# A change to a kernel

A Trainium2 kernel in raw Bass. Each change is traced through the code before it is run; then its result is given, and at the end why.

## The inputs

From the reference program:

~~~python
D_MODEL = 1024
BATCH = 1
SEQ = 256
DEPTH = 2
RW_HEADS = 8
RW_HEAD_DIM = 64
RW_WIDTH = RW_HEADS * RW_HEAD_DIM
RW_DECAY_LORA = 64
RW_AAA_LORA = 64
RW_GATE_LORA = 128
RW_MV_LORA = 32
RW_GN_EPS = 64e-5
SSM_HEADS = 8
SSM_HEAD_DIM = 64
SSM_INNER = SSM_HEADS * SSM_HEAD_DIM
SSM_GROUPS = 2
SSM_STATE = 128
SSM_CONV = 4
SSM_CHUNK = 128
SSM_CONV_DIM = SSM_INNER + 2 * SSM_GROUPS * SSM_STATE
SSM_NORM_GROUP = SSM_INNER // SSM_GROUPS
RET_HEADS = 8
RET_HEAD_DIM = 64
RET_WIDTH = RET_HEADS * RET_HEAD_DIM
RET_CHUNK = 128
ROPE_BASE = 10000.0
N_BRANCH = 3
BRANCH_WIDTH = 512
D_FF = 2816
N_EXPERTS = 8
TOP_K = 2
D_FF_EXPERT = 3584
N_DENSE = (DEPTH + 1) // 2
N_MOE = DEPTH // 2
RMS_EPS = 1e-6
RW_COLS = 3 * RW_WIDTH + RW_DECAY_LORA + RW_AAA_LORA + RW_GATE_LORA
SSM_COLS = SSM_INNER + SSM_CONV_DIM + SSM_HEADS
RET_COLS = 4 * RET_WIDTH
GATE_COLS = N_BRANCH * D_MODEL
IN_COLS = RW_COLS + SSM_COLS + RET_COLS + GATE_COLS
~~~

The reference program's inputs, by name, type and shape:

~~~text
x: float32 [1, 256, 1024]
norm1_w: float32 [2, 1024]
w_in: float32 [2, 1024, 8456]
rw_mu: float32 [2, 1792]
rw_w_up: float32 [2, 64, 512]
rw_w0: float32 [2, 512]
rw_a_up: float32 [2, 64, 512]
rw_a0: float32 [2, 512]
rw_g_up: float32 [2, 128, 512]
rw_k_k: float32 [2, 512]
rw_k_a: float32 [2, 512]
rw_r_k: float32 [2, 8, 64]
rw_gn_w: float32 [2, 512]
rw_gn_b: float32 [2, 512]
rw_v_down: float32 [1, 512, 32]
rw_v_up: float32 [1, 32, 512]
rw_v0: float32 [1, 512]
ssm_conv_w: float32 [2, 1024, 4]
ssm_conv_b: float32 [2, 1024]
ssm_dt_bias: float32 [2, 8]
ssm_a_log: float32 [2, 8]
ssm_d: float32 [2, 8]
ssm_norm_w: float32 [2, 512]
w_branch: float32 [2, 3, 512, 1024]
w_out: float32 [2, 1024, 1024]
norm2_w: float32 [2, 1024]
ffn_wg: float32 [1, 1024, 2816]
ffn_wu: float32 [1, 1024, 2816]
ffn_wd: float32 [1, 2816, 1024]
moe_router: float32 [1, 1024, 8]
moe_wg: float32 [1, 8, 1024, 3584]
moe_wu: float32 [1, 8, 1024, 3584]
moe_wd: float32 [1, 8, 3584, 1024]
final_norm_w: float32 [1024]
~~~

## The kernel

This version passes the check below. Parts that the changes do not touch are left out, as marked.

~~~python
from contextlib import ExitStack
import numpy as np
import concourse.bass as bass
from concourse import mybir
ALU = mybir.AluOpType
ACT = mybir.ActivationFunctionType
AX = mybir.AxisListType
F32 = mybir.dt.float32
F32R = mybir.dt.float32r
I32 = mybir.dt.int32
U32 = mybir.dt.uint32
P = 128
T = 256
TT = T // P
D = 1024
KT = D // P
W = 512
CT = W // P
HEADS, DH = 8, 64
DEPTH = 2
# ... lines 21 to 51 left out
def moe_plan():
# ... lines 53 to 62 left out
    act[LAG - 1].append(("rows", 0))
    pe[5].append(("combine", 0))
    pe[7].append(("combine", 1))
    dve[7].append(("add", 0))
    dve[9].append(("add", 1))
    at = first(MOE_SEQ, "g", FCH - 1) + 1
    dve[at - 8].append(("onehot", 0))
    pe[at].append(("gather", 0))
    dve[at + 2].append(("scaled", 0))
    act[at + 3].append(("xhigh", 0))
    dve[at + 4].append(("xlow", 0))
# ... lines 74 to 83 stand in the diff
def offsets(table):
    at, out = 0, {}
    for name, n in table:
        out[name] = (at, n)
        at += n
    return out, at
CONST_AT, CONST_N = offsets(CONSTS)
COL_AT, COL_N = offsets(COLS)
ROW_AT, ROW_N = offsets(ROWS)
def constants():
    f = np.float32
# ... lines 95 to 99 left out
    c["ucent"] = -rate * np.concatenate([strict.astype(np.float64) - mid, incl.astype(np.float64) - mid], 1)
    c["mask4"] = np.concatenate([strict, incl, strict, incl], 1)
    c["ident"] = np.eye(P)
    merge = []
    for b in (1, 2, 4, 8, 16, 32, 64):
        merge.append((s // (2 * b) == t // (2 * b)) & (s % (2 * b) < b) & (t % (2 * b) >= b))
    c["merge"] = np.concatenate(merge, 1)
    c["rest"] = (s > t)
# ... lines 108 to 110 left out
    half = DH // 2
    inv = (np.float32(10000.0) ** (-np.arange(half, dtype=f) / f(half))).astype(f)
# ... lines 113 to 118 left out
    c["decay"] = np.concatenate(dec, 1)
    c["zeta"] = np.exp((P - 1 - s) * lg[None, :]) * DH ** -0.5
    c["xi"] = np.exp((s + 1.0) * lg[None, :])
    c["headsel"] = (s // DH == np.arange(2)[None, :])
    c["iota8"] = np.broadcast_to(np.arange(8), (P, 8))
    c["slot"] = np.broadcast_to(np.arange(P), (P, P))
    c["neghalf"] = np.full((P, 1), -0.5)
    return np.ascontiguousarray(np.concatenate([np.asarray(c[n], f) for n, _ in CONSTS], 1))
PER = dict(sumsq=2, rstd=1, xn=2, hT=4,
# ... lines 128 to 131 left out
           qraw=4, qcos=4, rot_used=4, qkT=4, rv=2, rgsig=2, rgate=2, scT=4, kz=1, kv_zero=1, kvbd=2,
           ry_used=2, rc_used=1, ret_ss=2, ret_rstd=2, yret=2,
           rw_raw=7, raw_zero=1, xm=14, xw_tanh=1, xg_sig=1, lwz=2, lw=2, gtok=2, a_sig=4, e1=4, e2=4,
# ... lines 135 to 137 left out
           gsig=12, brprod=12, merged=12, mT=4, xmix=4,
# ... lines 139 to 147 left out
def trunk(nc, t):
    ctx = ExitStack()
    with ctx:
# ... lines 151 to 153 left out
        def sem(name):
            name = SHARE[name][0] if name in SHARE else name
            if name not in sems:
                sems[name] = ctx.enter_context(nc.semaphore("s_" + name))
            return sems[name]
# ... lines 159 to 172 left out
        const = sb("const", CONST_N)
        pcol = sb("pcol", DEPTH * COL_N)
# ... lines 175 to 180 left out
        router = sb("router", KT * 8)[:, :].rearrange("p (k n) -> p k n", k=KT)
# ... lines 182 to 195 left out
        def cst(name, i=0, n=None):
            a, m = CONST_AT[name]
            n = m if n is None else n
            return const[:, a + i * n:a + i * n + n]
        def col(l, name, i, n=1):
            a = l * COL_N + COL_AT[name][0] + i
            return pcol[:, a:a + n]
# ... lines 203 to 312 left out
        where, turn, left = {}, {"G": 0, "A": 0}, {}
        base = {"G": 0, "A": 4}
        filled = [0] * 8
        def open_bank(pe, pool, name, sig, l, k):
            b = base[pool] + turn[pool] % 4
            turn[pool] += 1
            if b in left:
                need(pe, *left[b])
            left[b] = (sig, l, k)
            filled[b] += 1
            where[name] = (b, filled[b])
            return psum[b]
        def full(mm, name):
            mm.then_inc(sem(f"full{where[name][0]}"), 1)
# ... lines 327 to 330 left out
        slabs, spent_by = [], {}
        def use_slab(pe, key):
            n = len(slabs)
            slabs.append(key)
            pe.wait_ge(sem(f"slab{n % SLOTS}"), 16 * (n // SLOTS + 1))
            return slab[:, n % SLOTS, :]
# ... lines 337 to 350 left out
        def _(pe):
            mm, tr = nc.tensor.matmul, nc.tensor.transpose
            ident = cst("ident")
            def spent(n, name):
                spent_by[n] = (f"full{where[name][0]}", where[name][1])
            def norm(n):
                need(pe, "xn", n, 2)
                for j in range(4):
                    b = open_bank(pe, "G", ("xT", n, j), "hT", n, j + 1)
                    for i in range(2):
                        for tt in range(TT):
                            m = tr(b[:, i * T + tt * P:i * T + tt * P + P],
                                   xn[:, tt, (2 * j + i) * P:(2 * j + i + 1) * P], ident)
# ... lines 364 to 371 left out
            def token_tile(b, w, tt):
                for k in range(KT):
                    m = mm(b[:, :], hT[:, k, tt * P:(tt + 1) * P], w[:, k, :], start=k == 0, stop=k == KT - 1)
                return m
            def view(s, cols=W):
                return s[:, 0:KT * cols].rearrange("p (k n) -> p k n", k=KT)
            def pairs(l, key, jobs):
                w = view(use_slab(pe, key), 256 if len(jobs) == 1 else W)
                for n, (name, sig, k) in enumerate(jobs):
                    b = open_bank(pe, "G", name, sig, l, k)
                    full(channel_pair(b, w, 2 * P * n), name)
                spent(len(slabs) - 1, name)
            def tiles(l, key, names, sig, k0):
                w = view(use_slab(pe, key))
                for tt in range(TT):
                    b = open_bank(pe, "G", names[tt], sig, l, k0 + tt + 1)
                    full(token_tile(b, w, tt), names[tt])
                spent(len(slabs) - 1, names[-1])
            def turn_y(l, i, src, sig, k):
                per = 4 if i == 1 else 1
                k0 = {1: 0, 2: 8, 0: 10}[i]
                for tt in range(TT):
                    need(pe, sig, l, tt + 1)
                    b = open_bank(pe, "A", ("yT", l, i, tt), "yT", l, k0 + per * (tt + 1))
                    for c in range(CT):
                        m = tr(b[:, c * P:(c + 1) * P], src[:, tt, c * P:(c + 1) * P], ident)
                    full(m, ("yT", l, i, tt))
            def ssm(l):
                pe.wait_ge(sem("params"), PARAMS[l])
                b = open_bank(pe, "G", ("dt", l), "dt_raw", l, 1)
                for tt in range(TT):
                    for k in range(KT):
                        m = mm(b[:, 8 * tt:8 * tt + 8], hT[:, k, tt * P:(tt + 1) * P], wdt[:, k, :],
                               start=k == 0, stop=k == KT - 1)
                full(m, ("dt", l))
# ... lines 407 to 412 stand in the diff
                    m = mm(b[:, 8 * i:8 * i + 8], lhs, a_tok[:, 8 * tt:8 * tt + 8], start=True, stop=True)
                full(m, ("cs", l))
                need(pe, "a_bcast", l, 1)
                for tt in range(TT):
                    for g in range(2):
                        b = open_bank(pe, "A", ("seg", l, tt, g), "seg", l, 4 * (2 * tt + g + 1))
                        for h in range(4):
                            m = mm(b[:, h * P:(h + 1) * P], s_ab[:, 8 * tt + 4 * g + h, :], cst("mask4", 1, 128),
                                   start=True, stop=True)
                        full(m, ("seg", l, tt, g))
                tiles(l, ("z", l), [("z", l, tt) for tt in range(TT)], "zsilu", 0)
                need(pe, "xbcT", l, 8)
                for tt in range(TT):
                    b = open_bank(pe, "A", ("cb", l, tt), "cbm", l, tt + 1)
                    for g in range(2):
                        m = mm(b[:, g * P:(g + 1) * P], s_xbc[:, 4 + g, tt * P:(tt + 1) * P],
                               s_xbc[:, 6 + g, tt * P:(tt + 1) * P], start=True, stop=True)
                    full(m, ("cb", l, tt))
                for tt in range(TT):
                    b = open_bank(pe, "A", ("xst", l, tt), "xs_tok", l, tt + 1)
                    for c in range(CT):
                        m = tr(b[:, c * P:(c + 1) * P], s_xbc[:, c, tt * P:(tt + 1) * P], ident)
                    full(m, ("xst", l, tt))
                b = open_bank(pe, "A", ("bt", l), "b_tok", l, 1)
# ... lines 437 to 442 stand in the diff
                for g in range(2):
                    m = mm(b[:, g * T:(g + 1) * T], s_bt[:, g * P:(g + 1) * P], s_xdd[:, g * T:(g + 1) * T],
                           start=True, stop=True)
                full(m, ("st", l))
                for tt in range(TT):
                    need(pe, "gmat", l, 2 * tt + 2)
                    need(pe, "xdt", l, tt + 1)
                    b = open_bank(pe, "A", ("yd", l, tt), "yd_used", l, tt + 1)
                    for h in range(HEADS):
                        m = mm(b[:, h * DH:(h + 1) * DH], s_G[:, tt, h, :], s_xdt[:, tt, h * DH:(h + 1) * DH],
                               start=True, stop=True)
                    full(m, ("yd", l, tt))
                need(pe, "st_sb", l, 1)
                b = open_bank(pe, "A", ("yo", l), "yo_used", l, 1)
                for g in range(2):
# ... lines 458 to 467 stand in the diff
                    full(mm(b[:, :], cst("swap"), r_raw[:, 2 * j:2 * j + 2, :], start=True, stop=True), ("rot", l, j))
                tiles(l, ("rv", l), [("rv", l, tt) for tt in range(TT)], "rv", 0)
                tiles(l, ("rg", l), [("rg", l, tt) for tt in range(TT)], "rgate", 0)
                need(pe, "qkT", l, 4)
                for tt in range(TT):
                    for q in range(2):
                        b = open_bank(pe, "A", ("sc", l, tt, q), "scT", l, 2 * tt + q + 1)
                        for i in range(4):
                            m = mm(b[:, i * P:(i + 1) * P], r_qk[64 * q:64 * q + 64, 4 + i, tt * P:(tt + 1) * P],
                                   r_qk[64 * q:64 * q + 64, i, tt * P:(tt + 1) * P], start=True, stop=True)
                        full(m, ("sc", l, tt, q))
                b = open_bank(pe, "A", ("kt", l), "kz", l, 1)
                for c in range(CT):
                    m = tr(b[:, c * P:(c + 1) * P], r_qk[:, 4 + c, 0:P], ident)
                full(m, ("kt", l))
                need(pe, "kz", l, 1)
                need(pe, "rv", l, 2)
                b = open_bank(pe, "A", ("kv", l), "kvbd", l, 2)
                for c in range(CT):
                    m = mm(b[:, c * P:(c + 1) * P], r_kz[:, c * P:(c + 1) * P], r_v[:, 0, c * P:(c + 1) * P],
                           start=True, stop=True)
                full(m, ("kv", l))
                for tt in range(TT):
                    need(pe, "scT", l, 2 * tt + 2)
                    b = open_bank(pe, "A", ("ry", l, tt), "ry_used", l, tt + 1)
                    for h in range(HEADS):
# ... lines 494 to 510 stand in the diff
                    full(mm(b[:, :], w_xm[0:64, 12, tt * P:(tt + 1) * P], wa_up[0:64, :], start=True, stop=True),
                         ("lw", l, tt))
                for j in range(2):
                    b = open_bank(pe, "A", ("a", l, j), "a_sig", l, 2 * j + 2)
                    for i in range(2):
                        c = 2 * j + i
                        m = mm(b[:, i * T:(i + 1) * T], wa_up[64:128, c * P:(c + 1) * P], w_xm[64:128, 12, :],
                               start=True, stop=True)
                    full(m, ("a", l, j))
                need(pe, "xg_sig", l, 1)
# ... lines 521 to 529 left out
                for c in range(CT):
                    b = open_bank(pe, "A", ("cum", l, c), "e2", l, c + 1)
                    for tt in range(TT):
                        m = mm(b[:, tt * T:(tt + 1) * T], w_lw[:, tt, c * P:(c + 1) * P], cst("ucent"),
# ... lines 534 to 550 left out
                for tt in range(TT):
                    b = open_bank(pe, "A", ("vT", l, tt), "vtok", l, tt + 1)
                    for c in range(CT):
                        m = tr(b[:, c * P:(c + 1) * P], w_xm[:, 8 + c, tt * P:(tt + 1) * P], ident)
                    full(m, ("vT", l, tt))
                need(pe, "rk", l, 1)
                b = open_bank(pe, "A", ("bon", l), "bon", l, 1)
                for tt in range(TT):
                    for c in range(CT):
                        m = mm(b[:, 8 * tt + 2 * c:8 * tt + 2 * c + 2], w_sq[:, c, tt * P:(tt + 1) * P], cst("headsel"),
                               start=True, stop=True)
                full(m, ("bon", l))
                need(pe, "kb", l, 2)
                for i, src in enumerate((w_k, w_b)):
                    b = open_bank(pe, "A", ("kbt", l, i), "kb_tok", l, i + 1)
# ... lines 566 to 574 stand in the diff
                    c, p0 = h // 2, 64 * (h % 2)
                    b = open_bank(pe, "A", ("A", l, tt, h), "AT", l, 8 * tt + h + 1)
                    rhs = w_ar[p0:p0 + 64, c, tt, :, :]
                    mm(b[:, 0:256], w_b[p0:p0 + 64, c, tt * P:(tt + 1) * P], rhs, start=True, stop=True)
                    full(mm(b[:, 256:512], w_k[p0:p0 + 64, c, tt * P:(tt + 1) * P], rhs, start=True, stop=True),
                         ("A", l, tt, h))
                for g in range(2):
                    need(pe, "XTi", l, 2 * tt + g + 1)
                    b = open_bank(pe, "A", ("X0", l, tt, g), "Xi", l, 2 * tt + g + 1)
                    for i in range(4):
                        m = tr(b[:, i * P:(i + 1) * P], w_XT[:, 4 * g + i, :], ident)
# ... lines 586 to 620 left out
                        for h in (2 * c, 2 * c + 1):
                            for i, (lhs, rhs) in enumerate(terms):
                                m = mm(b[:, h * DH:(h + 1) * DH], lhs(h), rhs(h), start=(tt == 0 and i == 0),
                                       stop=i == len(terms) - 1, skip_group_check=True)
                    full(m, (name, l, tt))
                if tt:
                    need(pe, "Sbd", l, 2)
                heads_product("w", "w_tok", [(lambda h: w_AT[:, h, 2, :], lambda h: w_vt[:, tt, h * DH:(h + 1) * DH])], 0)
                need(pe, "w_tok", l, tt + 1)
                need(pe, "XTu", l, 12 * tt + 12)
                b = open_bank(pe, "A", ("u", l, tt), "u_tok", l, tt + 1)
# ... lines 632 to 637 stand in the diff
                if tt == 0:
                    need(pe, "kb_tok", l, 2)
                    b = open_bank(pe, "A", ("S", l), "Sbd", l, 2)
                    for c in range(CT):
                        s = slice(c * P, (c + 1) * P)
                        mm(b[:, s], w_kt[:, s], w_vt[:, 0, s], start=True, stop=False)
# ... lines 644 to 654 stand in the diff
                    need(pe, "yT", l, 12)
                    for half in range(2):
                        for tt in range(TT):
                            n += 1
                            b = open_bank(pe, "A", ("br", l, i, half, tt), "brprod", l, n)
                            for c in range(CT):
                                m = mm(b[:, :], yT[:, i, c, tt * P:(tt + 1) * P], w[:, c, half * W:(half + 1) * W],
                                       start=c == 0, stop=c == CT - 1)
                            full(m, ("br", l, i, half, tt))
                    spent(len(slabs) - 1, ("br", l, i, 1, 1))
                need(pe, "merged", l, 12)
                for j in range(4):
                    b = open_bank(pe, "G", ("mT", l, j), "mT", l, j + 1)
                    for i in range(2):
                        for tt in range(TT):
                            m = tr(b[:, i * T + tt * P:i * T + tt * P + P],
                                   xn[:, tt, (2 * j + i) * P:(2 * j + i + 1) * P], ident)
                    full(m, ("mT", l, j))
                need(pe, "mT", l, 4)
                for half in range(2):
                    tiles(l, ("out", l, half), [("out", l, half, tt) for tt in range(TT)], "xmix", 2 * half)
            def dense():
# ... lines 677 to 681 left out
                for n, (kind, ch, q) in enumerate(DENSE_SEQ):
                    if q == 0:
                        use_slab(pe, ("f" + kind, ch))
# ... lines 685 to 703 left out
                    else:
# ... lines 705 to 707 left out
                        for tt in range(TT):
                            for half in range(2):
                                out, ws = psum[4 + 2 * tt + half], slice(half * W, (half + 1) * W)
# ... lines 711 to 716 left out
                    if q == nq - 1:
                        spent_by[len(slabs) - 1] = ("q_lo", n + 1)
            def route():
                b = open_bank(pe, "G", ("route",), "lg", 0, 1)
                pe.wait_ge(sem("router"), 16)
                for tt in range(TT):
                    for k in range(KT):
                        m = mm(b[:, 8 * tt:8 * tt + 8], hT[:, k, tt * P:(tt + 1) * P], router[:, k, :],
# ... lines 725 to 727 left out
                strict = cst("mask4", 0, 128)
                sel = [sel9[:, tt, 0:N_EXP] for tt in range(TT)]
                b = open_bank(pe, "G", ("rank",), "rank", 0, 2)
# ... lines 731 to 743 left out
            def gates_of(g, par):
                pe.wait_ge(sem("m_xf"), 2 * g + 2)
                for tt in range(TT):
                    m = tr(psum[6][:, tt * P:(tt + 1) * P], e_G[:, tt, :], ident)
                up(m, "m_gather")
            def combine(p, e, par, tt):
# ... lines 750 to 752 left out
                for half in range(2):
                    up(mm(psum[6 + half][:, :], e_GT[:, par, tt * P:(tt + 1) * P], e_y[:, half * W:(half + 1) * W],
                          start=True, stop=True), "m_comb")
            def experts(p):
# ... lines 757 to 760 left out
                with pe.Fori(0, N_EXP // 2) as pair:
                    for par in range(2):
                        e = 2 * pair + (par + N_EXP * p)
                        for i, (kind, ch, q) in enumerate(MOE_SEQ):
                            for what, a in plan[i]:
                                if what == "turn":
# ... lines 767 to 771 left out
                                    for f in range(4):
                                        m = tr(psum[6 + a % 2][:, f * P:(f + 1) * P],
                                               e_h[:, a % 2, f * P:(f + 1) * P], ident)
# ... lines 775 to 789 left out
                            if kind == "d":
                                for half in range(2):
                                    out, ws = psum[4 + half], slice(half * W, (half + 1) * W)
                                    begin, end = ch == 0 and q == 0, ch == FCH - 1 and q == 3
                                    mm(out[:, :], e_hh[:, ch % 2, q, :], hi[:, ws], start=begin, stop=False)
                                    mm(out[:, :], e_hl[:, ch % 2, q, :], hi[:, ws], start=False, stop=False)
                                    m = mm(out[:, :], e_hh[:, ch % 2, q, :], lo[:, ws], start=False, stop=end)
                            else:
                                out = psum[2 * (ch % 2) + (kind == "u")]
                                for k in range(2):
                                    kt, ws = 2 * q + k, slice(k * W, (k + 1) * W)
                                    mm(out[:, :], e_xh[:, par, kt, :], hi[:, ws], start=kt == 0, stop=False)
                                    mm(out[:, :], e_xl[:, par, kt, :], hi[:, ws], start=False, stop=False)
                                    m = mm(out[:, :], e_xh[:, par, kt, :], lo[:, ws], start=False, stop=kt == KT - 1)
                            up(m, "m_used")
                e = N_EXP * (p + 1)
                for tt in range(TT):
                    combine(p, e, 1, tt)
                pe.wait_ge(sem("m_add"), 4 * p + 4 * e + 4)
            pe.wait_ge(sem("const"), 16)
            for l in range(DEPTH):
                norm(2 * l)
                ssm(l)
                retention(l)
                rwkv(l)
                merge(l)
                norm(2 * l + 1)
                if l == 0:
                    dense()
                else:
                    route()
            need(pe, "rank", 0, 2)
            for _ in range(RING):
                up(pe.nop(), "m_used")
            experts(0)
            overflow(pe, experts)
        DENSE_SLAB0 = slabs.index(("fg", 0))
        @block.sync
        def _(sp):
# ... lines 829 to 832 left out
            def src(key):
                k, l = key[0], key[1]
                if k in ("lora", "rwk", "rwr", "rwv", "xbc", "z", "rqk", "rv", "rg", "gate"):
                    c0 = {"lora": 3 * W, "rwk": W, "rwr": 0, "rwv": 2 * W, "z": ssc,
# ... lines 837 to 839 left out
                    if k == "rqk":
                        c0 = ret + key[2] * W
                    if k == "gate":
                        c0 = gat + (2 * key[2] + key[3]) * W
                    n = 256 if k == "lora" else W
                    return w_in[l, :, c0:c0 + n].rearrange("(k p) n -> p k n", p=P), KT, n
                if k == "branch":
                    return t["w_branch"][l, key[2]].rearrange("(c p) n -> p c n", p=P), CT, D
                if k == "out":
                    return t["w_out"][l, :, key[2] * W:(key[2] + 1) * W].rearrange("(k p) n -> p k n", p=P), KT, W
                ch = key[1]
                if k in ("fg", "fu"):
                    n = min(W, D_FF - ch * W)
                    w = t["ffn_wg" if k == "fg" else "ffn_wu"]
# ... lines 854 to 864 stand in the diff
                s, k, c = src(key)
                sp.dma_start(slab[:, n % SLOTS, 0:k * c].rearrange("p (k n) -> p k n", k=k), s)\
                    .then_inc(sem(f"slab{n % SLOTS}"), 16)
            def half_slab_in(e0, ahead, h, wait):
                kind, ch, q = MOE_SEQ[2 * h]
                for name, value in wait:
                    sp.wait_ge(sem(name), value)
                s = t[{"g": "moe_wg", "u": "moe_wu", "d": "moe_wd"}[kind]][0, ahead:]
                if kind == "d":
                    s = s[bass.ds(e0, 1), ch * W + q * P:ch * W + (q + 2) * P, :]
                else:
                    s = s[bass.ds(e0, 1), q * 2 * P:(q + 2) * 2 * P, ch * W:(ch + 1) * W]
                s = s.rearrange("e (k p) n -> p (e k) n", p=P)
                sp.dma_start(e_raw[h % RAW].rearrange("p (k n) -> p k n", k=2 if kind == "d" else 4), s)\
                    .then_inc(sem(f"raw{h % RAW}"), 16)
            halves = NQ // 2
            def experts(p):
# ... lines 882 to 887 left out
                def rest(e0, more):
# ... lines 889 to 895 left out
                with sp.Fori(0, N_EXP - 1) as e0:
                    rest(e0, True)
                rest(N_EXP - 1, False)
            experts(0)
            overflow(sp, experts)
            sp.wait_ge(sem("normed"), 2)
            sp.dma_start(t["out"][0].rearrange("(t p) d -> p t d", p=P), xn).then_inc(sem("stored"), 16)
            sp.wait_ge(sem("stored"), 16)
        @block.scalar
        def _(act):
# ... lines 906 to 934 left out
            def ssm(l):
# ... lines 936 to 953 left out
                def decay(q):
                    need(act, "seg", l, 4 * q + 4)
                    up(A(s_L[:, q % 2], s_L[:, q % 2], ACT.Exp), "segexp")
                decay(0)
                decay(1)
# ... lines 959 to 963 left out
                decay(2)
                decay(3)
# ... lines 966 to 968 left out
            def retention(l):
                for j in range(4):
                    b = bank(act, ("qk", l, j))
                    up(copy(r_raw[:, 2 * j:2 * j + 2, :], b[:, :].rearrange("p (c t) -> p c t", c=2)), "qraw")
# ... lines 973 to 984 left out
            def rwkv(l):
                need(act, "raw_zero", l, 1)
                for j in range(7):
                    b = bank(act, ("rw", l, j))
                    c = RW_ORDER[j]
                    up(copy(w_raw[:, c:c + 2, 1:1 + T], b[:, :].rearrange("p (c t) -> p c t", c=2)), "rw_raw")
# ... lines 991 to 1042 left out
            def merge(l):
                n = 0
                for i in range(3):
                    for half in range(2):
                        for tt in range(TT):
                            b = bank(act, ("gate", l, i, half, tt))
                            up(A(gates[:, n, :], b[:, :], ACT.Sigmoid), "gsig")
# ... lines 1050 to 1079 left out
            def experts(p):
                def task(what, a, e, par):
# ... lines 1082 to 1087 left out
                    elif what == "rows":
                        for half in range(2):
                            act.wait_ge(sem("m_used"), RING + NQ * e)
                            up(copy(e_y[:, half * W:(half + 1) * W], psum[4 + half][:, :]), "m_y")
# ... lines 1092 to 1104 left out
                plan = moe_plan()[1]
                with act.Fori(0, N_EXP // 2) as pair:
                    for par in range(2):
                        e = 2 * pair + (par + N_EXP * p)
                        for i in range(NQ):
                            h = i // 2
                            if i % 2 == 0:
                                act.wait_ge(sem(f"raw{h % RAW}"), 16 * ((NQ // 2 // RAW) * e + h // RAW + 1))
                            act.wait_ge(sem("m_used"), NQ * e + i + 1)
                            up(copy(ring(i)[0], e_raw[h % RAW][:, (i % 2) * QUARTER:(i % 2 + 1) * QUARTER]), "m_hi")
# ... lines 1115 to 1125 stand in the diff
                merge(l)
                norm(2 * l + 1)
                if l == 0:
                    split_high()
                    dense()
            need(act, "brprod", DEPTH - 1, PER["brprod"])
            act.dma_start(finw, t["final_norm_w"].rearrange("(a d) -> a d", a=1).partition_broadcast(P))\
                .then_inc(sem("finw"), 16)
            for tt in range(TT):
                act.wait_ge(sem("top"), tt + 1)
                up(A(ex[:, tt:tt + 1], ex[:, tt:tt + 1], ACT.Exp), "topexp")
# ... lines 1137 to 1142 left out
        def _(dve):
# ... lines 1144 to 1153 left out
            def ssm(l):
# ... lines 1155 to 1202 left out
                def masked(tt):
                    b = bank(dve, ("cb", l, tt))
                    up(TTo(s_cb[:, tt], b[:, 0:256].rearrange("p (g n) -> p g n", g=2), rep(cst("mask4", 1, 128), 2),
# ... lines 1206 to 1240 left out
            def retention(l):
# ... lines 1242 to 1251 left out
                for tt in range(TT):
                    for q in range(2):
                        b = bank(dve, ("sc", l, tt, q))
                        up(TTo(r_sc[:, tt, q], b[:, :].rearrange("p (i n) -> p i n", i=4),
                               cst("decay", q, 512).rearrange("p (i n) -> p i n", i=4), ALU.mult), "scT")
                b = bank(dve, ("kt", l))
                up(TTo(r_kz.rearrange("p (h n) -> p h n", h=8), b[:, :].rearrange("p (h n) -> p h n", h=8),
                       over(cst("zeta"), DH), ALU.mult), "kz")
                for tt in range(TT):
# ... lines 1261 to 1265 left out
                    else:
                        b = bank(dve, ("rc", l))
                        up(TTo(yh, b[:, :].rearrange("p (h n) -> p h n", h=8), over(cst("xi"), DH), ALU.mult), "rc_used")
# ... lines 1269 to 1276 left out
            def rwkv(l):
                def c1024(ap):
                    return ap.rearrange("p c t -> p (c t)")
                def tile_pair(j):
                    c = RW_ORDER[j]
                    need(dve, "rw_raw", l, j + 1)
# ... lines 1283 to 1334 left out
                for tt in range(TT):
                    core(l, tt)
            def core(l, tt):
                for g in range(2):
                    for h in range(4 * g, 4 * g + 4):
                        b = bank(dve, ("A", l, tt, h))
                        up(TTo(w_AT[:, h].rearrange("p q n -> p (q n)"), b[:, :], cst("mask4"), ALU.mult), "AT")
                    own(dve, "AT")
                    hs = slice(4 * g, 4 * g + 4)
                    step(TTo(w_XT[:, hs, :], w_AT[:, hs, 0, :], rep(cst("merge", 0, 128), 4), ALU.mult))
                    up(TTo(w_XT[:, hs, :], w_XT[:, hs, :], rep(cst("ident"), 4), ALU.add), "XTi")
                    own(dve, "XTi")
                for v in range(LEVELS):
                    for g in range(2):
                        hs = slice(4 * g, 4 * g + 4)
                        if v < LEVELS - 1:
                            b = bank(dve, ("XU", l, tt, v, g))
                            if v == 0:
                                need(dve, "Xi", l, 2 * tt + g + 1)
                            up(TTo(w_X[:, hs, :], w_X[:, hs, :], b[:, :].rearrange("p (h n) -> p h n", h=4), ALU.add), "Xu")
                        b = bank(dve, ("XTU", l, tt, v, g))
                        up(TTo(w_XT[:, hs, :], w_XT[:, hs, :], b[:, :].rearrange("p (h n) -> p h n", h=4), ALU.add), "XTu")
                    own(dve, "XTu")
                    if v < LEVELS - 1:
                        own(dve, "Xu")
                if tt == 0:
                    need(dve, "S_zero", l, 1)
                    b = bank(dve, ("S", l))[:, :].rearrange("p (c n) -> p c n", c=CT)
                    for q in range(2):
                        s = slice(64 * q, 64 * q + 64)
                        up(TTo(w_S[s, :, s], b[s, :, s], over(sS[s, :], DH), ALU.mult), "Sbd")
                need(dve, "yraw", l, tt + 1)
                h8 = lambda ap: ap.rearrange("p (h n) -> p h n", h=8)
                step(V.tensor_reduce(m8[:, 0:8], h8(w_y), AX.X, ALU.add))
                step(TS(m8[:, 0:8], m8[:, 0:8], 1.0 / DH, None, ALU.mult))
                step(TTo(h8(w_y), h8(w_y), over(m8[:, 0:8], DH), ALU.subtract))
                step(TTo(w_t, w_y, w_y, ALU.mult))
                up(V.tensor_reduce(v8[:, 0:8], h8(w_t), AX.X, ALU.add), "rw_ss")
                own(dve, "rw_ss")
                step(TTo(h8(w_t), h8(w_vt[:, tt, :]), over(bons[:, 8 * tt:8 * tt + 8], DH), ALU.mult))
                need(dve, "rw_rstd", l, tt + 1)
                step(TTo(h8(w_y), h8(w_y), over(v8r[:, 0:8], DH), ALU.mult))
                step(TTo(w_y, w_y, row("gnw"), ALU.mult))
                step(TTo(w_y, w_y, row("gnb"), ALU.add))
                step(TTo(w_y, w_y, w_t, ALU.add))
                up(TTo(w_o[:, tt, :], w_y, w_g[:, tt, :], ALU.mult), "yrw")
            def merge(l):
                n = 0
                for i in range(3):
                    for half in range(2):
                        for tt in range(TT):
                            need(dve, "gsig", l, n + 1)
                            b = bank(dve, ("br", l, i, half, tt))
                            out = xn[:, tt, half * W:(half + 1) * W]
# ... lines 1389 to 1401 left out
                for half in range(2):
                    for tt in range(TT):
                        b = bank(dve, ("out", l, half, tt))
                        x = X[:, tt, half * W:(half + 1) * W]
# ... lines 1406 to 1411 left out
            def dense():
# ... lines 1413 to 1441 left out
                for tt in range(TT):
                    for half in range(2):
                        x = X[:, tt, half * W:(half + 1) * W]
                        up(TTo(x, x, psum[4 + 2 * tt + half][:, :], ALU.add), "xffn")
                own(dve, "xffn")
            def route():
# ... lines 1448 to 1451 left out
                for tt in range(TT):
# ... lines 1453 to 1456 left out
                    step(TS(oh1[:, s], cst("iota8"), idxf[:, 8 * tt:8 * tt + 1], None, ALU.is_equal))
                    step(TS(oh2[:, s], cst("iota8"), idxf[:, 8 * tt + 1:8 * tt + 2], None, ALU.is_equal))
# ... lines 1459 to 1472 left out
            def experts(p):
                def onehot(g, e0, par):
# ... lines 1475 to 1478 left out
                    for i, dst in ((1, e_P), (2, e_G)):
                        for tt in range(TT):
                            up(TS(dst[:, tt, :], cst("slot"), cur[:, tt:tt + 1], cur[:, 2 * i + tt:2 * i + tt + 1],
# ... lines 1482 to 1492 left out
                def add(e, tt):
                    for half in range(2):
                        dve.wait_ge(sem("m_comb"), 4 * p + 4 * e + 2 * tt + half + 1)
                        x = X[:, tt, half * W:(half + 1) * W]
                        up(TTo(x, x, psum[6 + half][:, :], ALU.add), "m_add")
# ... lines 1498 to 1528 left out
                    for par in range(2):
                        e = 2 * pair + (par + N_EXP * p)
                        for i in range(NQ):
                            h = i // 2
                            hi, lo = ring(i)
                            dve.wait_ge(sem("m_hi"), NQ * e + i + 1)
                            up(TTo(lo, e_raw[h % RAW][:, (i % 2) * QUARTER:(i % 2 + 1) * QUARTER], plain(hi),
                                   ALU.subtract), "m_lo")
                            for what, a in plan[i]:
                                task(what, a, e, 2 * pair + par, par)
                for tt in range(TT):
# ... lines 1540 to 1550 stand in the diff
                merge(l)
                norm(l, 2 * l + 1, "norm2")
                if l == 0:
                    split_low()
                    dense()
                else:
                    route()
            experts(0)
            overflow(dve, experts)
            up(V.tensor_copy(cur[:, 0:1], cur[:, 1:2]), "x_final")
            dve.wait_ge(sem("rstd_final"), 1)
# ... lines 1562 to 1565 left out
        def _(pool):
            G = nc.gpsimd
# ... lines 1568 to 1570 left out
            def rsqrt(out, x, n, scale, eps, sig):
                step(G.tensor_scalar(out, x, scale, eps, ALU.mult, ALU.add))
                up(G.tensor_tensor(out, out, cst("neghalf").to_broadcast([P, n]), ALU.pow), sig)
# ... lines 1574 to 1576 left out
            def ssm(l):
                if l:
                    need(pool, "xffn", 0, 4)
                up(G.memset(s_raw[:, :, 0:3], 0.0), "xbc_zero")
                need(pool, "dt_done", l, 2)
                up(G.tensor_copy(s_ab, over(a_tok, P)), "a_bcast")
                h8 = lambda ap: ap.rearrange("p (h n) -> p h n", h=8)
                for tt in range(TT):
                    need(pool, "xs_tok", l, tt + 1)
                    up(G.tensor_tensor(h8(s_xdt[:, tt, :]), h8(s_xs[:, tt, :]), over(dt_tok[:, 8 * tt:8 * tt + 8], DH),
# ... lines 1587 to 1589 left out
                up(G.tensor_tensor(h8(s_xdd), h8(s_xdt[:, 0, :]), over(ecs[:, 8:16], DH), ALU.mult), "xdd")
                for tt in range(TT):
                    up(G.tensor_tensor(h8(s_dx[:, tt, :]), h8(s_xs[:, tt, :]), over(row("dskip"), DH), ALU.mult), "dxs")
# ... lines 1593 to 1595 left out
            def retention(l):
                need(pool, "yT", l, 8)
                up(G.memset(r_kv, 0.0), "kv_zero")
                for j in range(4):
                    need(pool, "qraw", l, j + 1)
                    s = slice(2 * j, 2 * j + 2)
                    up(G.tensor_tensor(r_qk[:, s, :], r_raw[:, s, :], rep(cst("cos"), 2), ALU.mult), "qcos")
# ... lines 1603 to 1605 left out
            def rwkv(l):
                need(pool, "yT", l, 10)
                up(G.memset(w_raw[:, :, 0:1], 0.0), "raw_zero")
                up(G.memset(w_S, 0.0), "S_zero")
                for tt in range(TT):
                    for v in range(LEVELS):
                        for g in range(2):
                            if v == 0:
                                need(pool, "AT", l, 8 * tt + 4 * g + 4)
                            else:
                                bank(pool, ("P1", l, tt, v - 1, g))
                            hs = slice(4 * g, 4 * g + 4)
                            up(G.tensor_tensor(w_LT[:, hs, :], w_AT[:, hs, 0, :], rep(cst("merge", v + 1, 128), 4),
                                               ALU.mult), "LTm")
                    need(pool, "rw_ss", l, tt + 1)
                    rsqrt(v8r[:, 0:8], v8[:, 0:8], 8, 1.0 / DH, GN_EPS, "rw_rstd")
# ... lines 1622 to 1627 stand in the diff
                norm(2 * l + 1)
            pool.wait_ge(sem("sumsq"), 2 * (2 * DEPTH + 1))
            rsqrt(rs, ss, 2, 1.0 / D, RMS_EPS, "rstd_final")
def kernel(**inputs):
    import concourse.bacc as bacc
    from concourse.bass_utils import run_bass_kernel_spmd
    a = {k: np.ascontiguousarray(v) for k, v in inputs.items()}
    def tiles(v):
        v = np.asarray(v)
        return v.reshape(v.shape[0], -1, P).transpose(0, 2, 1)
    v0 = np.concatenate([np.zeros((DEPTH - len(a["rw_v0"]), W), np.float32), a["rw_v0"]], 0)
    cw = a["ssm_conv_w"].reshape(DEPTH, XBC_TILES, P, TAPS).transpose(0, 2, 1, 3).reshape(DEPTH, P, -1)
    pcol = np.concatenate([tiles(a["norm1_w"]), tiles(a["norm2_w"]), tiles(a["rw_mu"]), tiles(a["rw_k_k"]),
                           tiles(a["rw_k_a"]), tiles(a["rw_a0"]), tiles(a["rw_r_k"].reshape(DEPTH, -1)), tiles(v0),
                           tiles(a["ssm_norm_w"]), cw, tiles(a["ssm_conv_b"])], 2)
    prow = np.concatenate([a["rw_w0"], a["rw_gn_w"], a["rw_gn_b"], a["ssm_dt_bias"], a["ssm_a_log"], a["ssm_d"]], 1)
    feeds = dict(x=a["x"], const=constants(), pcol=np.ascontiguousarray(pcol), prow=np.ascontiguousarray(prow))
    for name in ("w_in", "rw_w_up", "rw_a_up", "rw_g_up", "rw_v_down", "rw_v_up", "w_branch", "w_out", "ffn_wg",
                 "ffn_wu", "ffn_wd", "moe_router", "moe_wg", "moe_wu", "moe_wd", "final_norm_w"):
# ... lines 1647 to 1653 left out
~~~

## The check

Each version is built for the chip and then run in the instruction-level simulator with its race detector on. The run must end, and the outputs must be finite and agree with the reference within bounds. A version can fail by a data race, a semaphore race, a deadlock, NaN or inf, wrong values, a read of memory that it has not written, or a refusal by the build. The simulator fills memory that was never written with NaN and refuses most reads of bytes that still belong to an earlier tile. The race detector takes semaphore waits and drains, with what follows from them, as order. Queue order serves between TensorE's matmuls and transposes, except in the row-tile case below; on another engine it does not order a compute instruction's write after an earlier compute instruction's read, whatever the distance. It also counts as data races, when nothing orders them, two engines on one PSUM bank and 32-partition quadrant, reads included; two matmuls from different row tiles of one tiling mode into one bank and quadrant; and two Pool instructions in which different Q7 cores both read or both write the same 16 partitions, the cores being counted from each operand's start partition. A wait on an engine's compute instruction covers its earlier compute instructions. Most reads of SBUF or PSUM bytes last written under another tensor's name are refused, padding included.

## Change 1, to the kernel above

~~~diff
--- before.py
+++ after.py
@@ -74,10 +74,10 @@
     pe[at + 7].append(("gates", 0))
     act[at + 9].append(("gates", 0))
     return pe, act, dve
-CONSTS = [("ucent", 256), ("mask4", 512), ("ident", 128), ("merge", 128 * 7), ("rest", 128),
+CONSTS = [("ident", 128), ("neghalf", 1), ("ucent", 256), ("mask4", 512), ("merge", 128 * 7), ("rest", 128),
           ("ones", 128), ("headones", 128), ("swap", 128), ("cos", 256), ("sin", 256),
-          ("decay", 1024), ("zeta", 8), ("xi", 8), ("headsel", 2), ("iota8", 8), ("slot", 128),
-          ("neghalf", 1)]
+          ("decay", 1024), ("zeta", 8), ("xi", 8), ("headsel", 2), ("iota8", 8), ("slot", 128)]
+FIRST_CONSTS = 129
 COLS = [("norm1", 8), ("norm2", 8), ("mu", 14), ("kk", 4), ("ka", 4), ("a0", 4), ("rk", 4),
         ("v0", 4), ("ssmn", 4), ("convw", 32), ("convb", 8)]
 ROWS = [("w0", 512), ("gnw", 512), ("gnb", 512), ("dtb", 8), ("alog", 8), ("dskip", 8)]
@@ -407,6 +407,7 @@
                 for s in range(2):
                     pairs(l, ("xbc", l, s), [(("xbc", l, 2 * s + j), "xbc_raw", 2 * s + j + 1) for j in range(2)])
                 need(pe, "dt_done", l, 2)
+                pe.wait_ge(sem("const"), 32)
                 b = open_bank(pe, "A", ("cs", l), "cs_sb", l, 1)
                 for i, (mask, tt) in enumerate((("incl", 0), ("incl", 1), ("rest", 0))):
                     lhs = cst("rest") if mask == "rest" else cst("mask4", 1, 128)
@@ -437,6 +438,7 @@
                 for g in range(2):
                     m = tr(b[:, g * P:(g + 1) * P], s_xbc[:, 4 + g, 0:P], ident)
                 full(m, ("bt", l))
+                query_keys(l, 0)
                 need(pe, "xdd", l, 1)
                 need(pe, "b_tok", l, 1)
                 b = open_bank(pe, "A", ("st", l), "st_sb", l, 1)
@@ -458,10 +460,11 @@
                     m = mm(b[:, g * T:(g + 1) * T], s_xbc[:, 6 + g, P:T], s_st[:, g * T:(g + 1) * T],
                            start=True, stop=True)
                 full(m, ("yo", l))
+                query_keys(l, 1)
                 turn_y(l, 1, s_y, "yssm", 0)
+            def query_keys(l, s):
+                pairs(l, ("rqk", l, s), [(("qk", l, 2 * s + j), "qraw", 2 * s + j + 1) for j in range(2)])
             def retention(l):
-                for s in range(2):
-                    pairs(l, ("rqk", l, s), [(("qk", l, 2 * s + j), "qraw", 2 * s + j + 1) for j in range(2)])
                 for j in range(4):
                     need(pe, "qraw", l, j + 1)
                     b = open_bank(pe, "A", ("rot", l, j), "rot_used", l, j + 1)
@@ -494,17 +497,28 @@
                         m = mm(b[:, h * DH:(h + 1) * DH], r_sc[:, tt, h % 2, h // 2, :],
                                r_v[:, tt, h * DH:(h + 1) * DH], start=True, stop=True)
                     full(m, ("ry", l, tt))
+                pairs(l, ("lora", l), [(("rw", l, 0), "rw_raw", 1)])
                 need(pe, "kvbd", l, 2)
                 b = open_bank(pe, "A", ("rc", l), "rc_used", l, 1)
                 for c in range(CT):
                     m = mm(b[:, c * P:(c + 1) * P], r_qk[:, c, P:T], r_kv[:, c, :], start=True, stop=True)
                 full(m, ("rc", l))
+                rwkv_in(l, 0)
                 turn_y(l, 2, r_y, "yret", 0)
+            def rwkv_in(l, s):
+                pairs(l, (("rwk", "rwr", "rwv")[s], l),
+                      [(("rw", l, 1 + 2 * s + j), "rw_raw", 2 + 2 * s + j) for j in range(2)])
+            def gate(l, i, half, tt):
+                if tt == 0:
+                    gate.w = view(use_slab(pe, ("gate", l, i, half)))
+                n = 4 * i + 2 * half + tt
+                b = open_bank(pe, "G", ("gate", l, i, half, tt), "gsig", l, n + 1)
+                full(token_tile(b, gate.w, tt), ("gate", l, i, half, tt))
+                if tt == TT - 1:
+                    spent(len(slabs) - 1, ("gate", l, i, half, tt))
             def rwkv(l):
-                pairs(l, ("lora", l), [(("rw", l, 0), "rw_raw", 1)])
-                for s in range(3):
-                    pairs(l, (("rwk", "rwr", "rwv")[s], l),
-                          [(("rw", l, 1 + 2 * s + j), "rw_raw", 2 + 2 * s + j) for j in range(2)])
+                for s in (1, 2):
+                    rwkv_in(l, s)
                 need(pe, "xw_tanh", l, 1)
                 for tt in range(TT):
                     b = open_bank(pe, "A", ("lw", l, tt), "lwz", l, tt + 1)
@@ -566,9 +580,12 @@
                     for c in range(CT):
                         m = tr(b[:, c * P:(c + 1) * P], src[:, c, 0:P], ident)
                     full(m, ("kbt", l, i))
+                gate(l, 0, 0, 0)
+                gate(l, 0, 0, 1)
                 need(pe, "ar", l, 2)
-                for tt in range(TT):
-                    core(l, tt)
+                core(l, 0)
+                core(l, 1)
+                gate(l, 0, 1, 1)
                 turn_y(l, 0, w_o, "yrw", 0)
             def core(l, tt):
                 for h in range(HEADS):
@@ -632,6 +649,8 @@
                 for h in range(HEADS):
                     m = mm(b[:, h * DH:(h + 1) * DH], w_XT[:, h, :], w_w[:, h * DH:(h + 1) * DH], start=True, stop=True)
                 full(m, ("u", l, tt))
+                if tt == 0:
+                    gate(l, 0, 1, 0)
                 need(pe, "u_tok", l, tt + 1)
                 heads_product("y", "yraw", [(lambda h: w_AT[:, h, 3, :], lambda h: w_vt[:, tt, h * DH:(h + 1) * DH]),
                                             (lambda h: w_AT[:, h, 1, :], lambda h: w_u[:, h * DH:(h + 1) * DH])], 1)
@@ -644,11 +663,10 @@
                         m = mm(b[:, s], w_bt[:, s], w_u[:, s], start=False, stop=True)
                     full(m, ("S", l))
             def merge(l):
-                n = 0
-                for i in range(3):
+                for i in (1, 2):
                     for half in range(2):
-                        tiles(l, ("gate", l, i, half), [("gate", l, i, half, tt) for tt in range(TT)], "gsig", n)
-                        n += 2
+                        for tt in range(TT):
+                            gate(l, i, half, tt)
                 n = 0
                 for i in range(3):
                     w = use_slab(pe, ("branch", l, i)).rearrange("p (c n) -> p c n", c=CT)
@@ -854,11 +872,13 @@
                     return w[0, :, ch * W:ch * W + n].rearrange("(k p) n -> p k n", p=P), KT, n
                 nf = min(4, 22 - 4 * ch)
                 return t["ffn_wd"][0, ch * W:ch * W + nf * P, :].rearrange("(f p) n -> p f n", p=P), nf, D
-            sp.dma_start(const[:, :], t["const"]).then_inc(sem("const"), 16)
             sp.dma_start(X, t["x"][0].rearrange("(t p) d -> p t d", p=P)).then_inc(sem("xin"), 16)
+            sp.dma_start(const[:, 0:FIRST_CONSTS], t["const"][:, 0:FIRST_CONSTS]).then_inc(sem("const"), 16)
             sp.dma_start(pcol[:, :].rearrange("p (l n) -> p l n", l=DEPTH), t["pcol"].rearrange("l p n -> p l n"))\
                 .then_inc(sem("pcol"), 16)
             for n, key in enumerate(slabs):
+                if n == 1:
+                    sp.dma_start(const[:, FIRST_CONSTS:], t["const"][:, FIRST_CONSTS:]).then_inc(sem("const"), 16)
                 if n >= SLOTS:
                     name, value = spent_by[n - SLOTS]
                     sp.wait_ge(sem(name), value)
@@ -1115,11 +1135,13 @@
                             for what, a in plan[i]:
                                 task(what, a, e, par)
                 task("rows", 0, N_EXP * (p + 1), 0)
-            act.dma_start(router, t["moe_router"][0].rearrange("(k p) n -> p k n", p=P)).then_inc(sem("router"), 16)
-            act.wait_ge(sem("pcol"), 16)
             for l in range(DEPTH):
                 params(l)
                 norm(2 * l)
+                if l == 0:
+                    act.wait_ge(sem("pcol"), 16)
+                    act.dma_start(router, t["moe_router"][0].rearrange("(k p) n -> p k n", p=P))\
+                        .then_inc(sem("router"), 16)
                 ssm(l)
                 retention(l)
                 rwkv(l)
@@ -1540,11 +1562,11 @@
                     add(N_EXP * (p + 1), tt)
                 own_adds = 4 * (p + 1) + 4 * N_EXP * (p + 1)
                 dve.wait_ge(sem("m_add"), own_adds)
-            dve.wait_ge(sem("const"), 16)
             dve.wait_ge(sem("pcol"), 16)
             x_ready(dve, 0)
             for l in range(DEPTH):
                 norm(l, 2 * l, "norm1")
+                dve.wait_ge(sem("const"), 32)
                 ssm(l)
                 retention(l)
                 rwkv(l)
@@ -1622,6 +1644,7 @@
             pool.wait_ge(sem("const"), 16)
             for l in range(DEPTH):
                 norm(2 * l)
+                pool.wait_ge(sem("const"), 32)
                 ssm(l)
                 retention(l)
                 rwkv(l)
~~~

### Trace

1. The hunks in order.
- CONSTS: `ident` and `neghalf` move to columns 0 to 128; `FIRST_CONSTS = 129`.
- PE `ssm`: new `pe.wait_ge(sem("const"), 32)` before the `cs` bank.
- PE `ssm`: `query_keys(l, 0)` after `bt`, `query_keys(l, 1)` after `yo`; both are removed from `retention`. This touches the timing of the G banks and of `qraw`/`r_raw`.
- PE `retention`: the `lora` pair and `rwkv_in(l, 0)` move in from `rwkv`; a new `gate` helper.
- PE `rwkv` and `core`: four gate tiles of branch 0 move in from `merge`; `merge` keeps i = 1, 2.
- SP: the const load becomes two DMAs, both `then_inc(sem("const"), 16)`; the second is issued at n == 1.
- ACT: the `pcol` wait and the router DMA move behind `norm(0)`.
- DVE: the wait on `const` 16 is removed; a wait on 32 follows each `norm1`.
- Pool: keeps `const` 16, adds 32 after `norm(2 * l)`.

2. Layout. `offsets(CONSTS)` and `constants()` both walk CONSTS, so host and chip agree. `ident` is 128 columns at 0, `neghalf` is 1 column at 128, total 129, equal to `FIRST_CONSTS`. Both DMAs are fp32 over 128 partitions with contiguous rows. Offsets count elements, so alignment holds at column 129. The two column ranges are disjoint and together cover the tile.

3. The `const` semaphore. Increments: DMA A, `const[:, 0:FIRST_CONSTS]`, +16; DMA B, `const[:, FIRST_CONSTS:]`, +16. SP order: X, A, pcol, then the loop. n = 0 issues slab 0. n = 1 issues B before its slab. The only printed wait in the loop is under `if n >= SLOTS:`, and at n = 1 it stands after B. At n = 0 it would need SLOTS = 0, which `n % SLOTS` excludes. So SP issues B with no wait on A and no wait on any engine that waited on A.

4. Who waits for 16? PE keeps `pe.wait_ge(sem("const"), 16)` before the layer loop and then reads `ident` in the transposes of `norm(0)`. Pool keeps `pool.wait_ge(sem("const"), 16)` before its `norm(0)`; its `rsqrt` reads `cst("neghalf")`. Both mean "A has landed". Can 16 be met otherwise? The Trainium skill, "DMA: Bandwidth & Descriptors", states that a DMA posts its 16 as separate +1 writes from engines that finish independently, that completion is not FIFO per issuing engine, and that with two DMAs in flight on one semaphore a wait can pass on the later one's early completions. Here the count can reach 16 as, for example, 12 from A and 4 from B, or in ordering terms from B alone. Nothing places B's increment after the two waits at 16. The wait at 16 can therefore be met by different increments, and this holds from the program structure, on any schedule.

5. Consequence. If the wait at 16 is not taken as covering A, the reads of `ident` by PE and `neghalf` by Pool are unordered against A's write. That is a data race on `const`, but it comes after the ambiguous wait and follows from it. The waits at 32 need both DMAs whole and are unambiguous.

6. Reads of the second part before a wait at 32. PE before its new wait runs `norm`, the `dt` matmuls (`hT`, `wdt`) and the `xbc` pairs; the printed lines use only `ident`. `cst("rest")` and `mask4` come after the wait. Pool's `ssm` follows its wait at 32. DVE lost its wait before `norm1`; the body of DVE `norm` is left out, so whether it reads `const` cannot be told. The ACT `params` and `norm` bodies are also left out, so their use of `pcol` before the moved wait is not decided here.

7. Bank rotation. G has banks 0 to 3, `turn["G"] % 4`. Layer 0: xT 0–3 take banks 0–3, dt 0, xbc 0–3 take 1, 2, 3, 0, z 1, 2. Then qk0, qk1 take 3, 0 and wait on `xbc_raw` 3 and 4, which PE has already passed through `xbcT` 8. qk2, qk3 take 1, 2 and wait on `zsilu`, as before the change. rv0, rv1 take 3, 0 and wait on `qraw` 1, 2, after the `rot` loop has needed `qraw` 4. The relative order of G openings up to `rw` 6 is unchanged, so these waits are the same pairs. ACT reads the qk banks only in its `retention`, after its `ssm`; PE opens no G bank in between that needs `qraw`, and `turn_y` uses A. No cycle forms here.

8. `r_raw` and `w_raw`. ACT copies into `r_raw` after `bank(act, ("qk", l, j))`. Previously that implied PE had finished all of `ssm`, `turn_y` included. Now it implies only `bt` done for j = 0, 1 and `yo` done for j = 2, 3. Whether `r_raw` shares bytes with `s_*` tiles depends on allocation lines that are left out. Pool's `need(pool, "yT", l, 8)` before the `r_kv` memset remains. For `w_raw`, ACT has `need(act, "raw_zero", l, 1)`, and Pool issues that memset after `need(pool, "yT", l, 10)`, so the earlier `rw` banks do not pull the copies forward.

9. Retention banks. rg0, rg1 take 1, 2; rw0 takes 3 (waits on `rv` 1), rw1 takes 0 (`rv` 2), rw2 takes 1 (`rgate` 1). `rv` 2 was needed before `kv`. `rgate` 1 is produced in lines left out; the printed lines show no dependence of it on `turn_y`. rw3 takes 2, rw4 takes 3 and waits on `rw_raw` 1, after `turn_y(l, 2, ...)`, which supplies `yT` 10.

10. Gates. Counting the printed G openings, gate n = 0..3 take the four banks after rw6 and wait on `rw_raw` 4 to 7, all produced early in ACT's `rwkv`. n = 4 waits on `gsig` 1, in `merge`, after `turn_y`. Numbering `4 * i + 2 * half + tt` matches ACT's n order. Slab use: `gate(l, 0, 1, 0)` takes its slab in `core(l, 0)`; no other `use_slab` is printed before `gate(l, 0, 1, 1)`, so `gate.w` and `len(slabs) - 1` name the right slab. `hT` is rewritten only from `mT` onward.

11. Weighing. The PE reordering closes on the printed lines, with aliasing of `r_raw` and the moved `pcol` wait undecided. The certain fault is met at the very start: two unordered DMAs increment `const`, while PE and Pool still wait for 16. The data race on `ident` or `neghalf` is its consequence and ranks second. The forecast is failure by a semaphore race on `const`.

Verdict before the run: it fails with a semaphore race (chance of passing: 7 in 100).

### Result

The version failed with a semaphore race.

~~~text
SemaphoreRace: Pool (I-15144) waits for semaphore $100 s_const >= 16, which can be met by SP (I-8045) (incremented it to 16) and also by SP (I-8048) (incremented it to 32): on hardware the wait may pass after either.
~~~

## Trying a fix

Step 4 found it: Pool (I-15144) waits for `s_const` at 16, while SP (I-8045) and SP (I-8048), the two const loads, increment it unordered, to 16 and 32. The second must follow the first's completion; one SP wait covers Pool's and PE's waits without another semaphore.

~~~diff
--- before.py
+++ after.py
@@ -879,4 +879,5 @@
             for n, key in enumerate(slabs):
                 if n == 1:
+                    sp.wait_ge(sem("const"), 16)
                     sp.dma_start(const[:, FIRST_CONSTS:], t["const"][:, FIRST_CONSTS:]).then_inc(sem("const"), 16)
                 if n >= SLOTS:
~~~

The second load's increments now follow all 16 that the waits at 16 count, so only the first load can meet them. The first load waits for no engine, so SP cannot deadlock there, and the totals stay 16 and 32. The remaining risk is hidden: `r_raw` may share bytes with `s_*` tiles now that the `qk` banks fill earlier, and left-out bodies may read `pcol` or `const` too soon. A pass is more likely than not. Chance of passing: 77 in 100.

The patched version passed the check.

The run confirms that the ordered second load removes the race; the patched version was not run on a chip. The patch gives up the overlap of the two constant loads, and slabs from n = 1 on are issued behind that wait. The other hunks of change 1 stand.

## Why change 1 failed

A wait for at least a count of DMA increments is safe against an increment that it did not count only if that increment is ordered after the wait or after the counted increments. The Trainium skill, "DMA: Bandwidth & Descriptors", gives the reason: the 16 engines finish independently. Before the change, one DMA alone incremented `const`. A chip could be harmed too: the page reports stale reads measured on trn2 with a shared semaphore (not run for this kernel).

The trace in hindsight. Step 4 decided it, on the unwaited issue order found in step 3; both hold.

Steps 6, 8 and 9 rested on left-out lines: DVE and ACT `norm`, ACT `params`, the allocation of `r_raw`, the producer of `rgate`. The patched version keeps the moved `pcol` wait, the removed early DVE wait and the whole PE reordering, so its pass closes those doubts for the check, though it does not show what the left-out lines hold. The data race on `ident` and `neghalf`, which step 5 gives as a consequence of the ambiguous wait, was not reported; in the patched version a wait at 16 again covers the first load.

To carry over. When one load is split into two DMAs that can be in flight together, check every wait on their semaphore: while the two are unordered on a shared semaphore, only a wait for the full total is unambiguous. A wait for the first part needs its own semaphore, or a second DMA that is issued only after the first has completed or after every such wait has passed.
